# A change to a kernel

A Trainium2 kernel in raw Bass. Each change is traced through the code before it is run; then its result is given, and at the end why.

## The inputs

From the reference program:

~~~python
D_MODEL = 1024
BATCH = 1
SEQ = 512
DEPTH = 1
EPS = 1e-6
NEG_INF = -1e30
FORCE_SCORE = 1e4
N_BRANCH = 3
GMLP_WIDTH = 1024
GMLP_GROUPS = 4
GMLP_GROUP_DIM = GMLP_WIDTH // GMLP_GROUPS
GMLP_CHUNK = 128
NSA_HEADS = 16
NSA_KV_GROUPS = 4
NSA_HEAD_DIM = 64
NSA_HPG = NSA_HEADS // NSA_KV_GROUPS
NSA_Q_WIDTH = NSA_HEADS * NSA_HEAD_DIM
NSA_KV_WIDTH = NSA_KV_GROUPS * NSA_HEAD_DIM
CMP_BLOCK = 32
CMP_STRIDE = 16
CMP_HIDDEN = 256
SEL_BLOCK = 64
SEL_TOP_N = 16
WINDOW = 512
NSA_Q_CHUNK = 64
RNN_WIDTH = 1024
RNN_HEADS = 16
RNN_HEAD_DIM = RNN_WIDTH // RNN_HEADS
CONV_WIDTH = 4
LRU_C = 8.0
D_FF = -(-8 * D_MODEL // (3 * 256)) * 256
IN_SPLITS = (GMLP_WIDTH, GMLP_WIDTH, NSA_Q_WIDTH, 6 * NSA_KV_WIDTH, N_BRANCH * NSA_HEADS, RNN_WIDTH, RNN_WIDTH, N_BRANCH * D_MODEL)
D_IN = sum(IN_SPLITS)
DEPTH_2 = 2
ATT_PATTERNS = ((128, 1), (512, 4), (2048, 16))
N_ATT_GROUPS = 3
ATT_HEADS_PER_GROUP = 4
ATT_HEAD_DIM = 128
ATT_OUT = ATT_HEADS_PER_GROUP * ATT_HEAD_DIM
def setup_inputs(seed=0):
    out = dict(first_inputs(seed))
    for name, value in second_inputs(seed + 1).items():
        if name != "x":
            out[name + "_2"] = value
    return out
def setup_inputs(seed=0):
    import zlib
    import numpy as np
    out = dict(_drawn_inputs(seed))
    spreads = {}
    factors = {'gmlp_ln_g': 2.895,
     'gmlp_ln_b': 3.111,
     'nsa_pe_k': 8.0,
     'rnn_ba': 6.623,
     'rnn_bx': 4.555,
     'norm_w_2': 8.0,
     'b_ada_2': 8.0,
     'ret_gn_w_2': 8.0,
     'final_norm_w_2': 5.71}
    for name, (base, spread) in spreads.items():
        noise = np.random.default_rng([zlib.crc32(name.encode()), seed]).standard_normal(out[name].shape)
        drawn = base * np.exp(spread * noise) if base else spread * noise
        out[name] = __import__('jax').numpy.asarray(drawn.astype(out[name].dtype))
    for name, factor in factors.items():
        out[name] = (out[name] * factor).astype(out[name].dtype)
    return out
~~~

## The kernel

This version passes the check below. Parts that the changes do not touch are left out, as marked.

~~~python
import numpy as np
import concourse.bass as bass
from concourse import mybir
from contextlib import ExitStack
S = 512
D = 1024
KT = D // 128
TT = S // 128
D_FF = 2816
FT = D_FF // 128
EPS = 1e-6
NEG = -1e30
# ... lines 13 to 27 left out
R0 = 72
# ... lines 29 to 34 left out
        self.sem, self.step, self.n, self.at = sem, step, 0, {}
# ... lines 36 to 42 left out
    def by(self, *key):
        return self, self.at.get(key, 0) if Signal.counting else self.at[key]
# ... lines 45 to 47 left out
    def then_inc(self, sem, step):
        return self
    def wait_ge(self, sem, value):
        pass
# ... lines 52 to 64 left out
def f(ap):
    return ap.bitcast(F32)
# ... lines 67 to 102 left out
    def __init__(self, name, sqs, acc, before=None, by="dve"):
        self.name, self.sqs, self.acc, self.before, self.by = name, sqs, acc, before, by
# ... lines 105 to 117 left out
def program(nc, A, out):
# ... lines 119 to 126 left out
    def at(name, kb, shape, dt=F32):
        return nc.alloc_sbuf_tensor_at(name, shape, dt, offset=base + int(round(kb * 1024)))
    banks = [ctx.enter_context(nc.psum_tensor(f"bank{i}", [128, 512], F32)) for i in range(8)]
# ... lines 130 to 216 left out
    O2 = at("O2", 56, [128, KT, 512])
    n2 = [at(f"n2{i}", R0 + 104 + 2 * i, [128, 512]) for i in range(4)]
    n3 = [at(f"n3{i}", R0 + 128 + 2 * i, [128, 512]) for i in range(3)]
    hb = by_half(n3[0], n3[1], n2[0])
# ... lines 221 to 227 stand in the diff
    mB = at("mB", R0 + 95, [128, 1936])
    stat = [at(f"stat{i}", R0 + 102.625 + .5 * i, [128, 128]) for i in range(2)]
    vfB = [at(f"vfB{i}", R0 + 128 + 2 * i, [128, 512]) for i in range(2)]
    YAT = at("YAT", R0 + 104, [128, 4, 512])
# ... lines 232 to 236 left out
    rv = [(at(f"rv_hi{i}", R0 + 48 + 12 * i, [128, TT, 256], F32R), at(f"rv_lo{i}", R0 + 52 + 12 * i, [128, TT, 256], F32R)) for i in range(2)]
    rot = [at(f"rot{i}", o, [128, 512]) for i, o in enumerate((R0 + 8, R0 + 10, R0 + 32, R0 + 34))]
    aB = [(at(f"aB_hi{i}", R0 + 72 + 4 * i, [128, 512], F32R), at(f"aB_lo{i}", R0 + 74 + 4 * i, [128, 512], F32R)) for i in range(4)]
    oB = at("oB", R0 + 88, [128, TT, 256])
# ... lines 241 to 280 left out
    att_scored, att_turned, att_valued = signal("att_scored"), signal("att_turned"), signal("att_valued")
# ... lines 282 to 286 left out
    act_rot, act_att, act_ret, act_proj = signal("act_rot"), signal("act_att"), signal("act_ret"), signal("act_proj")
# ... lines 288 to 290 left out
    dve_ffn, dve_rot, dve_att, dve_ret = signal("dve_ffn"), signal("dve_rot"), signal("dve_att"), signal("dve_ret")
# ... lines 292 to 294 left out
    class Order:
        def __init__(self, e):
            self.e, self.passed = e, {}
        def wait_ge(self, *points):
            for s, value in flat(points):
                if self.passed.get(s, 0) < value:
                    self.e.wait_ge(s.sem, value)
                    self.passed[s] = value
        def nothing(self, *args, **kw):
            pass
        load_start = load_x = load_masks = load_cmp = load_gmlp = load_c = load_ada = load_x_again = nothing
        load_angles = load_dilated = load_decay = load_slab = store = wait_stores = nothing
        constants = ready_sqrt = warm = soft_begin = soft_recip = soft_z = soft_series = soft_scale = soft_end = nothing
        gained = roots_out = nothing
        square = add_square = add_pair = row_sums = row_spread = root = inverse = h_scaled = h_rounded = h_rest = nothing
        round_weights = rest_weights = tile_sums = token_sums = nothing
        cmp_pairs = cmp_zero = cmp_block = cmp_hidden = cmp_gelu = cmp_keys = cmp_values = nothing
        conv = gate_sums = gate_tanh = rec_start = rec_decay = rec_gain = rec_root = rec_scan = nothing
        keys_high = keys_low = query_split = query_rest = value_split = branch_gate = branch_gates_end = rg_gate = nothing
        gelu_u = gelu_v = keep_causal = mix_sums = mix_rows = mix_stats = mix_norm = mix_bias = mix_chunks = mix_scaled = mix_times = nothing
        twice = cmp_qk = cmp_softmax = cmp_weights = cmp_turn = qk = least = exps = weights = turn = high_part = low_part = nothing
# ... lines 316 to 322 stand in the diff
        def stream(self):
            self.src = [(A[x], i) for x in ("wa", "wb") for i in range(A[x].shape[0])]
            self.t, self.sent, self.cut, self.old = 0, 0, 0, 0
            self.slot, self.free = {}, list(ring)
            self.slot_free, self.stays = {x: [] for x in ring}, {x: True for x in ring}
# ... lines 328 to 398 left out
        def run(self, gen):
            for n in gen:
                self.tick(n or 1)
        def product(self, X, key, evac, kt=KT, singly=False):
            b = self.main.take()
            for k in range(kt):
                tile, ends = self.tile(), k == kt - 1
                names = [(*key, 0)] * ends + [("slab", tile.s)] * tile.ends + [(*key, "k", k)] * singly
                self.tile_sums(banks[b][:, :], tile, X, k, ALL, k == 0, ends, self.freed[b], names)
                if tile.ends:
                    self.slab_done(tile.s)
                if singly:
                    X.spent_k[k] = sums.by(*key, "k", k)
                if ends:
                    X.spent = sums.by(*key, 0)
                    self.freed[b] = evac(banks[b][:, :], sums.by(*key, 0), ALL)
                yield 1
        def product_t(self, X, key, width, spots, evac, tokens=lambda x, t: x[:, 128 * t:128 * t + 128]):
            per, most = 1024 // width, len(spots) - 1
            full = [t for t in range(most + 1) if t == most or spots[t][0] != spots[t + 1][0]]
            done = 0
            for k in range(KT):
                if k % per == 0:
                    s, slab, ready = self.whole()
                    hi, lo = (x[:, :, :].rearrange("p k n -> p (k n)") for x in (slab.hi, slab.lo))
                cols = slice(width * (k % per), width * (k % per) + width)
                for t, (b, c) in enumerate(spots):
                    ends = k == KT - 1 and t in full
                    slab_ends = t == most and (k % per == per - 1 or k == KT - 1)
                    names = [(*key, t)] * ends + [("slab", s)] * slab_ends
                    self.token_sums(banks[b][:, c:c + width], tokens(X.hi[k], t), tokens(X.lo[k], t), hi[:, cols], lo[:, cols],
                                    k == 0 and c == 0, ends, [on(X.h[k], ALL), ready, self.freed[b]], on(X.l[k], ALL), names)
                    if ends:
                        self.freed[b] = evac(t, b, sums.by(*key, t))
                    if slab_ends:
                        self.slab_done(s)
                    if t == most and k == KT - 1:
                        X.spent = sums.by(*key, t)
                    done += width
                    if done >= 512:
                        done -= 512
                        yield 1
        def halves(self, parts, before=None, after=None, deep=1, cuts={}, calm=False):
# ... lines 442 to 593 left out
            def evac(o, done, c):
                h = 0 if c == HALF[0] else 1
                if self.rooted[h]:
                    self.cmp_pairs(x, i, o, done, c)
                else:
                    self.unrooted[h].append(lambda: self.cmp_pairs(x, i, o, done, c))
                return [dve_cmp.by("pairs", x, i, c.start)]
# ... lines 601 to 628 left out
            def evac(o, done, c):
                self.conv(j, o, done)
                return [dve_rnn.by("conv", j, 3)]
# ... lines 632 to 664 left out
            def evac(o, done, c):
                def split():
                    for odd in range(2):
                        if gp:
                            yield 2 - odd
                        self.keys_high(gp, br, odd, o, done)
                    for odd in range(2):
                        if gp or odd == 0:
                            yield 2 if gp else 1
                        self.keys_low(gp, br, odd, o)
                self.later(split())
                return [dve_kqv.by("k", gp, br, 1)]
            return evac
        def evac_q(self, j):
            def evac(o, done, c):
                self.query_split(j, o, done)
                def rest():
                    if 3 < j < KT - 1:
                        yield 1
                    self.query_rest(j, o)
                    self.q_there[j] = True
                if 3 < j < KT - 1:
                    self.later(rest())
                else:
                    for _ in rest():
                        pass
                return [dve_kqv.by("q", j)]
            return evac
        def evac_v(self, gp):
            def evac(t, b, done):
                n = 1 if gp == 0 else 2
                self.value_split(gp, t, n, b, done)
                if gp:
                    if b not in self.main.which:
                        self.spots.append(b)
                    return [dve_kqv.by("v", gp, t)]
                self.branch_gate(t, b)
                self.spots.append(b)
                return [act_kqv.by("gate", t)]
# ... lines 704 to 717 left out
            def evac(o, done, c):
                self.rg_gate(j, o, done)
                return [act_rg.by("gelu", j)]
            return evac
        def evac_u(self, j):
            def evac(o, done, c):
                self.gelu_u(j, o, done)
                self.u_there[j] = True
                return [act_gmlp.by("u", j)]
            return evac
        def evac_vt(self, i):
            def evac(t, b, done):
                self.gelu_v(i, t, b, done)
                return [act_gmlp.by("v", i, t)]
# ... lines 732 to 833 left out
        def valued_(self, u, s, k):
# ... lines 835 to 839 left out
            ob = self.o_at
# ... lines 841 to 878 left out
            def evac(o, done, c):
                self.merge_gate(n, o, done)
                return [act_nsa.by("gb", n)]
# ... lines 882 to 908 left out
            def evac(o, done, c):
                self.merge_b(n, o, done)
                return [dve_merge.by("b", n)]
            return evac
        def evac_g(self, br, n):
            def evac(o, done, c):
                self.merge_y(br, n, o, done)
                return [act_merge.by("g", br, n)]
            return evac
        def evac_br(self, br, n):
            def evac(o, done, c):
                self.merge_branch(br, n, o, done)
                return [dve_merge.by("part", br, n)]
# ... lines 922 to 924 left out
                def evac(o, done, c):
                    point = self.norm_add(N, n, o, done, c, scale=.5)
                    self.o_evac(name, dst, n, o, c, g, [done, before])
                    here = act_o.by(name, n, c.start)
                    for h in ((0, 1) if c == ALL else (c.start // 256,)):
                        o_ready[n, h] = here
                    return [point, here]
# ... lines 932 to 975 left out
            def evac(o, done, c):
                self.to_queries(L, hh, g, o, done, c, self.q_free[hh % 2])
                return [act_att.by("q", L, hh, g, c.start), dve_att.by("q", L, hh, g, c.start)]
            return evac
        def to_k(self, L, hh, g):
            def evac(o, done, c):
                self.to_keys(L, hh, g, o, done, c, self.k_free[hh % 2])
                return [dve_att.by("k", L, hh, g, c.start)]
            return evac
        def in_rows(self, key, hi, lo, *points):
            def evac(t, b, done):
                self.rows_split(key, t, hi(slice(t - 1, t + 1)), lo(slice(t - 1, t + 1)), b, [done, points])
                return [dve_att.by(*key, t)]
            return evac
        def turned_to(self, L, hh, g, *points):
            def evac(o, done, c):
                i = self.n_vf % 2
                self.n_vf += 1
                self.v_copy(L, hh, g, i, o, [done, self.vf_free[i]])
                self.to_turn.append((g, i))
                def turn(these):
                    yield 6
                    for g, i in these:
                        b = self.tb_.take()
                        self.v_turn(L, hh, g, i, b, self.freed[b], points)
# ... lines 1001 to 1010 stand in the diff
                self.run(self.product(H, ("bv", L, hh, g), self.turned_to(L, hh, g, free)))
        def silu(self, key, dst, *points):
            def evac(o, done, c):
                self.silu2(key, dst, o, [done, points])
                return [dve_att.by(*key)]
            return evac
        def attend(self, L, hh):
            i2 = hh % 2
# ... lines 1019 to 1072 left out
            def evac(o, done, c):
                if t == 0:
                    self.rotate_first(L, r, what, o, done, self.rot_free[what])
                    return [dve_ret.by("first", L, r, what)]
                i, j = self.n_vf % 2, (self.n_vf + 1) % 2
                self.n_vf += 2
                self.rotate_second(L, r, what, i, j, o, [done, self.vf_free[i], self.vf_free[j]])
                self.vf_free[i], self.vf_free[j] = pool_ret.by("turned", L, r, what, 0), pool_ret.by("turned", L, r, what, 1)
                def parts():
                    yield 5
                    self.rotate_split(L, r, what, places, points)
                    self.rot_free[what] = dve_ret.by("split", L, r, what, 1)
                    yield 0
                self.turns.append(self.later(parts()))
                return [dve_ret.by("second", L, r, what)]
            return evac
        def retain(self, L, r):
            i2 = r % 2
# ... lines 1091 to 1119 left out
            def evac(o, done, c):
                self.proj_gate(L, what, n, o, [done, self.gB_free[n % 2]])
                return [act_proj.by("g", L, what, n)]
            return evac
        def evac_att(self, L, n, *points):
            def evac(o, done, c):
                self.proj_att(L, n, o, [done, points])
                self.gB_free[n % 2] = dve_proj.by("att", L, n)
                return [dve_proj.by("att", L, n)]
            return evac
        def evac_ret(self, L, n, W_free):
            def evac(o, done, c):
                self.proj_ret(L, n, o, done, W_free)
                self.gB_free[n % 2] = dve_proj.by("ret", L, n)
                return [dve_proj.by("ret", L, n)]
            return evac
        def evac_out(self, L, n, N, x_ready, x_free):
            def evac(o, done, c):
                self.x_out(L, n, o, c, [done, [x_free[n, h] for h in range(2)]])
                for h in ((0, 1) if c == ALL else (c.start // 256,)):
                    x_ready[n, h] = dve_proj.by("x", L, n, c.start)
                self.norm_add(N, n, XR[:, n, c], dve_proj.by("x", L, n, c.start), c)
                if L:
                    self.weighted(n, c)
                return [dve_proj.by("x", L, n, c.start)]
# ... lines 1145 to 1153 left out
        def walk(self):
# ... lines 1155 to 1168 left out
            H = self.H = Split(each(Hhi), each(Hlo), KT)
# ... lines 1170 to 1331 left out
            def evac(o, done, c):
                self.ffn_gate(n, o, done, norm_done)
                return [dve_ffn.by("gate", n)]
            return evac
        def evac_up(self, n, norm_done):
            def evac(o, done, c):
                self.ffn_up(n, o, done, norm_done)
                return [dve_ffn.by("up", n)]
            return evac
        def rotations(self, norm_done):
# ... lines 1342 to 1344 left out
            for i, (period, bits, count) in enumerate(((8192 * np.pi, 6, 9), (2 * np.pi, 10, 5), (2 * np.pi, 10, 5))):
                self.angle_turns(i, period)
                rest = period
                for _ in range(count):
# ... lines 1349 to 1351 left out
                    part = np.round(rest / unit) * unit
# ... lines 1353 to 1356 left out
        def layer(self, L, H, x_ready, x_parts, x_chain, x_slots_free, layer_free):
# ... lines 1358 to 1360 left out
            begun = self.both(x_parts,
# ... lines 1362 to 1368 left out
            self.q_free, self.k_free, self.v_free = [begun, begun], [begun, begun], [begun, begun]
            self.vf_free, self.t_free, self.p_free = [begun, begun], [begun, begun], [begun, begun]
# ... lines 1371 to 1373 left out
            for hh in range(4):
                i2 = hh % 2
                v_free = self.v_free[i2]
                if hh:
                    self.dilated_values(L, hh, H, v_free)
                for g in range(3 if hh else 0):
                    self.run(self.product(H, ("bk", L, hh, g), self.to_k(L, hh, g)))
                for g in range(0 if hh else 2, 3):
# ... lines 1382 to 1389 stand in the diff
                    self.finish(task)
                task = self.later(self.attend(L, hh))
            self.rot_free, self.dec_free = {"q": begun, "k": begun}, [begun, begun]
            self.a_free, self.af_free, self.o_free = [begun] * 4, [begun] * 2, begun
            for r in range(4):
                i2 = r % 2
                v = [t[:, :, :].rearrange("p t (g n) -> p t g n", g=2) for t in rv[i2]]
                self.run(self.product_t(H, ("rv", L, r), 256, PAIRS,
                                        self.in_rows(("rv", L, r), *(lambda t, v=x: v[:, t, :, :] for x in v), self.v_free[i2])))
                for t in range(2):
                    self.run(self.product(H, ("rk", L, r, t), self.evac_turn(L, r, "k", t, rk[i2], self.k_free[i2])))
# ... lines 1401 to 1452 left out
    SUBS = [(gp, i, pp, odd) for gp in range(2) for i in range(TT) for pp in range(2) for odd in range(2)]
    PAIRS = [(6, 0), (6, 256), (7, 0), (7, 256)]
    ROWS = slice(0, 64), slice(64, 128)
    WIDTH = (128, 256, 256, 256, 256, 256, 256, 256)
    START = [sum(WIDTH[:n]) for n in range(8)]
# ... lines 1458 to 1463 stand in the diff
    def stat_parts(i2):
# ... lines 1465 to 1473 stand in the diff
        def load_start(self):
            self.e.dma_start(par[:, :], A["par"]).then_inc(*par_in(0))
        def load_x(self, i):
            c, ks = HALF[i // 2], slice(4 * (i % 2), 4 * (i % 2) + 4)
            self.e.dma_start(XR[:, ks, c], A["x"][:, ks, c]).then_inc(*x_in[i](0))
        def load_masks(self, part):
            if part == 0:
# ... lines 1481 to 1530 left out
    class Pe(Order):
        def mm(self, o, lhs, rhs, start, stop):
            return self.e.matmul(o, lhs, rhs, start=start, stop=stop)
        def mm3(self, o, lhs, rhs, start, stop):
            self.mm(o, lhs[0], rhs[0], start, False)
            self.mm(o, lhs[0], rhs[1], False, False)
            return self.mm(o, lhs[1], rhs[0], False, stop)
        def transpose(self, o, i):
            n = i.shape[0]
            return self.e.transpose(o, i, ident[0:n, 0:n])
# ... lines 1541 to 1587 left out
        def gate_sums(self, j, what, o, tile, bank_free, names):
            x = xs[j % 3]
            self.wait_ge(tile.h, act_rnn.by("xs", j), bank_free, dve_rnn.by("xs", j), tile.l)
            self.mm3(o, (tile.hi, tile.lo), (x[0][:, :], x[1][:, :]), True, True).then_inc(*sums.named(*names))
# ... lines 1592 to 1635 left out
        def cmp_times(self, u, v, ob):
# ... lines 1637 to 1639 left out
            self.mm(banks[ob][:, 0:256], vc[:, gp, odd, :], ct[v % 2][:, :], False, True).then_inc(*valued.named(*names))
        def v_turn(self, L, hh, g, i, b, bank_free, points):
            self.wait_ge(act_att.by("v", L, hh, g), bank_free)
# ... lines 1643 to 1645 left out
        def att_qk(self, L, hh, n, b, first, final, bank_free):
            q, k, x = qB[hh % 2][0], kB[hh % 2][0], slice(128 * n, 128 * n + 128)
            half_ = 0 if hh else 256
            self.wait_ge(act_att.by("q", L, hh, 0, half_), dve_att.by("q", L, hh, 0, half_), dve_att.by("k", L, hh, 0, half_), bank_free)
# ... lines 1650 to 1658 left out
        def att_qk_dilated(self, L, hh, n, b, bank_free):
            x = slice(128 * (n - 4), 128 * (n - 4) + 128)
            for g in (1, 2):
                q, k = qB[hh % 2][g], kB[hh % 2][g]
                k_half = 0 if hh else 256
                self.wait_ge(act_att.by("q", L, hh, g, 0), dve_att.by("q", L, hh, g, 0), dve_att.by("k", L, hh, g, k_half), bank_free)
# ... lines 1665 to 1668 left out
        def att_turn(self, L, hh, x, k, b, bank_free, t_free):
            c = 0
            for g, s, have in PACKS[x]:
                for f0, y in have:
                    n = 4 * (g > 0) + y
                    self.wait_ge((dve_att if n % 2 else pool_att).by("p", L, hh, n), bank_free)
                    ins = self.transpose(banks[b][:, c:c + 128], PB[hh % 2][:, f0:f0 + 128])
# ... lines 1676 to 1686 stand in the diff
        def att_times_dilated(self, L, hh, x, k, ob, bank_free):
            i2, c = hh % 2, 0
            self.wait_ge(act_att.by("t", L, hh, x), dve_att.by("t", L, hh, x), dve_att.by("vt", L, hh, 1), dve_att.by("vt", L, hh, 2), bank_free)
            for g, r, have in PACKS[x]:
                o = dilated_sums(ob, r)
                self.mm(o, vB12[i2][:, g - 1, 0, r, :], tB[k][:, :, c:c + 128], g == 1 and r % 2 == 0, False)
                ins = self.mm(o[:, 0, :], vB12[i2][:, g - 1, 1, r, :], tB[k][:, 0, c:c + 128], False, g == 2 and r % 2 == 1)
                c += 128
            ins.then_inc(*att_valued(L, hh, x))
        def ret_qk(self, L, r, mb, b, bank_free):
            i2, n = r % 2, 512 - 128 * mb
# ... lines 1698 to 1704 left out
        def ret_av(self, L, r, n, b, bank_free):
            i2, o = r % 2, banks[b][:, 256 * (n % 2):256 * (n % 2) + 256]
# ... lines 1707 to 1716 left out
    class Act(Order):
        def put(self, o, a, func=ACT.Copy, **kw):
            return self.e.activation(o, a, func, **kw)
# ... lines 1720 to 1807 left out
        def mix_norm(self):
            self.wait_ge(dve_gmlp.by("aggr", TT - 1))
# ... lines 1810 to 1874 left out
        def to_queries(self, L, hh, g, o, done, c, free):
# ... lines 1876 to 1879 left out
            ins.then_inc(*act_att("q", L, hh, g, c.start))
        def to_keys(self, L, hh, g, o, done, c, free):
# ... lines 1882 to 1886 left out
                ins = self.put(k[:, 0, :].rearrange("p (r t) -> p r t", r=4)[:, :, c.start // 4:c.stop // 4],
                               o.rearrange("p (t r) -> p r t", r=4))
            ins.then_inc(*act_att("k", L, hh, g, c.start))
        def rows_split(self, key, t, hi, lo, b, points):
            self.wait_ge(*points)
# ... lines 1892 to 1902 stand in the diff
        def silu2(self, key, dst, o, points):
            self.wait_ge(*points)
            self.put(dst, o, ACT.Tanh, scale=.5).then_inc(*act_att(*key))
        def att_exps(self, L, hh, n):
            st, row = stat[hh % 2], PB[hh % 2][:, START[n]:START[n] + WIDTH[n]]
            self.wait_ge(dve_att.by("least", L, hh, n))
            self.put(row, row, ACT.Exp, scale=-1., bias=st[:, n:n + 1], accum_out=st[:, 8 + n:9 + n]).then_inc(*act_att("exp", L, hh, n))
        def att_join(self, L, hh):
            d = stat[hh % 2][:, 32:48].rearrange("p (o x) -> p o x", o=2)
            self.wait_ge(dve_att.by("less", L, hh))
            self.put(d, d, ACT.Exp, scale=1.0).then_inc(*act_att("joined", L, hh))
        def att_turn(self, L, hh, x, k, b, bank_free, t_free):
            c = 128 * sum(len(have) for _, _, have in PACKS[x])
            self.wait_ge(att_turned.by("p", L, hh, x), t_free)
            self.put(tB[k][:, 0, 0:c], banks[b][:, 0:c]).then_inc(*act_att("t", L, hh, x))
        def att_apart(self, L, hh, ob):
            self.wait_ge(att_valued.by(L, hh, 1), self.begun, dve_att.by("yat", L, hh - 1) if hh else None)
# ... lines 1920 to 1922 left out
            ins.then_inc(*act_att("apart", L, hh))
# ... lines 1924 to 1941 left out
        def att_split(self, L, k, free):
            self.wait_ge(dve_att.by("yat", L, k), *free)
            self.put(YShi[:, k, :], YAT[:, k, :]).then_inc(*act_proj("ya", L, k))
# ... lines 1945 to 1954 left out
    class Dve(Order):
        def tt(self, o, a, b, op):
            return self.e.tensor_tensor(o, a, b, op)
# ... lines 1958 to 1963 left out
        def rest_weights(self, s, x, k, n, by):
            if by == "dve":
                self.wait_ge(w_rounded.by(s, k))
                self.tt(x.lo[:, k:k + n, :], x.raw[:, k:k + n, :], f(x.hi[:, k:k + n, :]), ALU.subtract).then_inc(*dve_rest(s, k))
# ... lines 1968 to 1973 left out
        def gained(self, h, k):
            c = HALF[h]
            self.wait_ge(act_norm.by("raw", k, h))
            self.stt(Glo[k][:, c], XR[:, k, c], P("g_pre_mix", k), f(Ghi[k][:, c]), ALU.mult, ALU.subtract).then_inc(*dve_norm("raw", k, h))
# ... lines 1978 to 1994 left out
        def h_rest(self, N, k, c, t, shift, odd, who):
# ... lines 1996 to 1999 left out
            if shift is not None:
                self.stt(Hlo[:, k, c], t, shift, f(Hhi[:, k, c]), ALU.add, ALU.subtract).then_inc(*dve_norm("rest", N.name, k, h))
            else:
                self.tt(Hlo[:, k, c], t, f(Hhi[:, k, c]), ALU.subtract).then_inc(*dve_norm("rest", N.name, k, h))
# ... lines 2004 to 2053 left out
        def cmp_keys(self, b, bank_free):
            self.wait_ge(cmp_sums.by("key"), dve_cmp.by("zero"))
            for g in range(4):
# ... lines 2057 to 2060 left out
                self.tt(dst[:, 1, :], o, f(dst[:, 0, :]), ALU.subtract).then_inc(*dve_cmp("key", g))
        def cmp_values(self, b, bank_free):
            self.wait_ge(cmp_sums.by("value"), dve_cmp.by("zero"), act_norm.by("h", "first", KT - 1, 1), pool_norm.by("rest", "first", KT - 1, 1))
            for g in range(4):
# ... lines 2065 to 2068 left out
                self.tt(dst[:, 64:128], o, f(dst[:, 0:64]), ALU.subtract).then_inc(*dve_cmp("value low", g))
                self.wait_ge(dve_cmp.now())
                self.e.tensor_copy(vc[64 + a:96 + a, g // 2, g % 2, :], dst).then_inc(*dve_cmp("value", g))
        def conv(self, j, o, done):
# ... lines 2073 to 2081 left out
            self.tt(l[:, :], x, f(h[:, :]), ALU.subtract).then_inc(*dve_rnn("xs", j))
# ... lines 2083 to 2085 left out
        def rec_gain(self, j):
# ... lines 2087 to 2090 left out
            self.stt(x, x, 2., x, ALU.subtract, ALU.mult).then_inc(*dve_rnn("square", j))
# ... lines 2092 to 2097 left out
        def keys_low(self, gp, br, odd, o):
            self.wait_ge(act_kqv.by("k", gp, br, odd), sums.by("gate", (5, 6)[br] if gp == 0 else 7, 1))
            self.tt(KS[gp][odd][ROWS[1 - odd], br, :], o[ROWS[odd], :], f(KS[gp][odd][ROWS[odd], br, :]), ALU.subtract).then_inc(
                *dve_kqv("k", gp, br, odd))
        def query_rest(self, j, o):
            self.wait_ge(act_kqv.by("q", j))
            self.tt(Ylo[:, j, :], o, f(Yhi[:, j, :]), ALU.subtract).then_inc(*dve_kqv("q", j))
        def value_split(self, gp, t, n, b, done):
            v = VS[gp][:, t + 1 - n:t + 1, :, :, :].rearrange("p t b o n -> p (t b o) n")
            self.wait_ge(act_kqv.by("v", gp, t))
            self.tt(v[:, :, 64:128], banks[b][:, 0:256 * n].rearrange("p (x n) -> p x n", n=64), f(v[:, :, 0:64]), ALU.subtract).then_inc(
                *dve_kqv("v", gp, t))
        def branch_gates_end(self):
            self.wait_ge(act_kqv.by("gate", TT - 1))
# ... lines 2112 to 2126 left out
        def mix_norm(self):
# ... lines 2128 to 2130 left out
            for t in range(TT):
                self.ts(VT[:, t, :], VT[:, t, :], aggr[:, t, 0:1], rstd[:, t:t + 1], ALU.subtract, ALU.mult).then_inc(*dve_gmlp("normed", t))
# ... lines 2133 to 2135 left out
        def mix_scaled(self, n, b):
            self.wait_ge(gmlp_sums.by("mixed", n), dve_gmlp.by("bias", n))
            self.stt(mix[n % 2][:, :, :], banks[b][:, :].rearrange("p (c t) -> p c t", c=TT), P("ln_g", n),
                     mt[n % 2][:, :].unsqueeze(1).broadcast_to([128, TT, 128]), ALU.mult, ALU.add).then_inc(*dve_gmlp("mixed", n))
# ... lines 2140 to 2142 left out
        def cmp_softmax(self, gp, i, b):
# ... lines 2144 to 2155 left out
            self.tt(c, c, mx.unsqueeze(2).broadcast_to([128, 8, 32]), ALU.subtract).then_inc(*dve_nsa("cmp less", gp, i))
# ... lines 2157 to 2187 left out
        def low_part(self, key, src, hi, lo):
            self.wait_ge(act_nsa.by("high", *key))
            self.tt(lo, src, f(hi), ALU.subtract).then_inc(*dve_nsa("low", *key))
# ... lines 2191 to 2212 left out
        def merge_split(self, br, k, free):
            src = (U, RG)[br]
            self.wait_ge(act_merge.by("y", br, k))
            self.tt(Ylo[:, k, :], src[:, k, :], f(Yhi[:, k, :]), ALU.subtract).then_inc(*dve_merge("y", br, k))
        def merge_branch(self, br, n, o, done):
# ... lines 2218 to 2221 left out
            self.stt(tmp[:, :], G2[n % 2][:, :], 1., o, ALU.add, ALU.mult).then_inc(*dve_merge("part", br, n))
            self.wait_ge(dve_merge.now())
            self.tt(M[:, n, :], M[:, n, :], tmp[:, :], ALU.add).then_inc(*dve_merge("m sum", br, n))
            if br:
                self.wait_ge(act_merge.by("m", n))
                self.tt(MSlo[:, n, :], M[:, n, :], f(MShi[:, n, :]), ALU.subtract).then_inc(*dve_merge("m", n))
# ... lines 2228 to 2236 left out
        def first_gated(self, i):
# ... lines 2238 to 2242 left out
            self.tt(Flo[:, i, :], f2[i][:, :], f(Fhi[:, i, :]), ALU.subtract).then_inc(*dve_ffn("f", i))
# ... lines 2244 to 2247 left out
        def ffn_up(self, n, o, done, norm_done):
# ... lines 2249 to 2252 left out
            self.tt(Flo[:, n, :], f2[i][:, :], f(Fhi[:, n, :]), ALU.subtract).then_inc(*dve_ffn("f", n))
# ... lines 2254 to 2265 left out
        def angle_part(self, part):
            self.wait_ge(dve_rot.now())
            self.stt(ang[:, :], ang_n[:, :], -part, ang[:, :], ALU.mult, ALU.add).then_inc(*dve_rot("part", dve_rot.n))
# ... lines 2269 to 2273 left out
        def to_queries(self, L, hh, g, o, done, c, free):
            hi, lo = qB[hh % 2][g]
            self.wait_ge(act_att.by("q", L, hh, g, c.start))
            for part, bs_, x, ys in query_places(g, c):
                ins = self.tt(queries(lo, g, part, bs_), tokens(o, g, x, ys), f(queries(hi, g, part, bs_)), ALU.subtract)
            ins.then_inc(*dve_att("q", L, hh, g, c.start))
        def to_keys(self, L, hh, g, o, done, c, free):
            self.wait_ge(act_att.by("k", L, hh, g, c.start))
            k = kB[hh % 2][g]
            if g == 0:
                ins = self.tt(k[:, 1, c], o, f(k[:, 0, c]), ALU.subtract)
            else:
                hi, lo = (k[:, i, :].rearrange("p (r t) -> p r t", r=4)[:, :, c.start // 4:c.stop // 4] for i in range(2))
                ins = self.tt(lo, o.rearrange("p (t r) -> p r t", r=4), f(hi), ALU.subtract)
            ins.then_inc(*dve_att("k", L, hh, g, c.start))
# ... lines 2289 to 2294 stand in the diff
            self.tt(lo, banks[b][:, :].rearrange("p (s n) -> p s n", s=TT), f(hi), ALU.subtract).then_inc(*dve_att("vt", L, hh, g))
        def silu2(self, key, dst, o, points):
            self.wait_ge(act_att.by(*key))
            self.stt(dst, dst, 1., o, ALU.add, ALU.mult).then_inc(*dve_att(*key))
        def att_least(self, L, hh, n, b, first, p_free):
            i2, w = hh % 2, WIDTH[n]
            dst, mk, a = PB[i2][:, START[n]:START[n] + w], mB[:, START[n]:START[n] + w], stat[i2][:, n:n + 1]
# ... lines 2302 to 2309 left out
        def att_join(self, L, hh):
# ... lines 2311 to 2313 left out
            for x in range(2):
                y = st[:, 32 + 32 * x:64 + 32 * x].rearrange("p (k x y) -> p k x y", k=2, x=4)
                self.wait_ge(act_att.by("exp", L, hh, 7))
# ... lines 2317 to 2324 left out
            self.tt(d, A_.unsqueeze(1).broadcast_to([128, 2, 8]), mine[:, :, 0, :], ALU.subtract).then_inc(*dve_att("less", L, hh))
        def att_weights(self, L, hh):
            i2 = hh % 2
            st, A_, L_, F_ = stat_parts(i2)
            mine, d, e_ = st[:, 0:32].rearrange("p (o k x) -> p o k x", o=2, k=2), st[:, 32:48], st[:, 48:64]
            self.wait_ge(act_att.by("joined", L, hh))
# ... lines 2331 to 2342 left out
        def att_turn(self, L, hh, x, k, b, bank_free, t_free):
            c = 128 * sum(len(have) for _, _, have in PACKS[x])
            self.wait_ge(act_att.by("t", L, hh, x))
            self.tt(tB[k][:, 1, 0:c], banks[b][:, 0:c], f(tB[k][:, 0, 0:c]), ALU.subtract).then_inc(*dve_att("t", L, hh, x))
        def att_add(self, L, hh, r, ob):
            self.wait_ge(att_valued.by(L, hh, 3), act_att.by("apart", L, hh))
# ... lines 2349 to 2354 left out
        def att_out(self, L, hh):
            self.wait_ge(dve_att.now(), dve_att.by("za", L, hh))
            self.tt(YAT[:, hh, :], YAT[:, hh, :], tmpB[:, :], ALU.mult).then_inc(*dve_att("yat", L, hh))
# ... lines 2358 to 2362 left out
        def rotate_second(self, L, r, what, i, j, o, points):
            self.wait_ge(*points)
            self.tt(vfB[i][:, :], o, sin[:, :], ALU.mult).then_inc(*dve_ret("sine", L, r, what))
            self.tt(vfB[j][:, :], o, cos[:, :], ALU.mult).then_inc(*dve_ret("second", L, r, what))
        def rotate_split(self, L, r, what, places, points):
            for t in range(2):
                self.wait_ge(act_ret.by("split", L, r, what, t))
                self.tt(places[t][1][:, :], rot[(0 if what == "q" else 2) + t][:, :], f(places[t][0][:, :]), ALU.subtract).then_inc(
                    *dve_ret("split", L, r, what, t))
        def ret_decay(self, L, r, mb, b, af_free, a_free):
# ... lines 2373 to 2376 left out
            self.tt(aB[mb][1][:, 0:n], a[:, 0:n], f(aB[mb][0][:, 0:n]), ALU.subtract).then_inc(*dve_ret("a", L, r, mb))
# ... lines 2378 to 2383 left out
        def ret_aggr(self, L, r):
            st, ag = rstats[:, 0:24].rearrange("p (t n) -> p t n", t=TT), rstats[:, 24:32].rearrange("p (t n) -> p t n", t=TT)
            rs = rstats[:, 32:36]
            self.wait_ge(dve_ret.by("stats", L, r, TT - 1))
# ... lines 2388 to 2392 left out
            self.wait_ge(dve_ret.now(), act_ret.by("o", L, r, TT - 1))
            for t in range(TT):
                self.ts(oB[:, t, :], oB[:, t, :], ag[:, t, 0:1], rs[:, t:t + 1], ALU.subtract, ALU.mult).then_inc(*dve_ret("normed", L, r, t))
# ... lines 2396 to 2402 left out
        def proj_ret(self, L, n, o, done, W_free):
# ... lines 2404 to 2408 left out
            self.tt(WSlo[n], MB[n][:, :], f(WShi[n]), ALU.subtract).then_inc(*dve_proj("w", L, n))
        def att_split(self, L, k, free):
            self.wait_ge(act_proj.by("ya", L, k))
            self.tt(YSlo[:, k, :], YAT[:, k, :], f(YShi[:, k, :]), ALU.subtract).then_inc(*dve_proj("ya", L, k))
        def ret_split(self, L, k, free):
            self.wait_ge(act_proj.by("yr", L, k))
            self.tt(RSlo[:, k, :], ZR[k][:, :], f(RShi[:, k, :]), ALU.subtract).then_inc(*dve_proj("yr", L, k))
# ... lines 2416 to 2422 left out
    class Pool(Order):
        def rest_weights(self, s, x, k, n, by):
            if by == "pool":
                self.wait_ge(w_rounded.by(s, k))
                self.e.tensor_tensor(x.lo[:, k:k + n, :], x.raw[:, k:k + n, :], f(x.hi[:, k:k + n, :]), ALU.subtract).then_inc(*w_rest(s, k))
# ... lines 2428 to 2431 left out
        def h_rest(self, N, k, c, t, shift, odd, who):
            h = c.start // 256
            if who == "pool":
                self.wait_ge(act_norm.by("shifted" if shift is not None else "h", N.name, k, h))
                self.e.tensor_tensor(Hlo[:, k, c], t, f(Hhi[:, k, c]), ALU.subtract).then_inc(*pool_norm("rest", N.name, k, h))
# ... lines 2437 to 2448 left out
        def out_split(self, u, v):
# ... lines 2450 to 2453 left out
            self.e.tensor_tensor(Ylo[y], ov[v % 2][:, :, :], f(Yhi[y]), ALU.subtract).then_inc(*pool_nsa("y", v))
        def att_weights(self, L, hh):
            i2 = hh % 2
# ... lines 2457 to 2461 left out
        def rotate_second(self, L, r, what, i, j, o, points):
            a, b_ = rot[0:2] if what == "q" else rot[2:4]
            self.wait_ge(dve_ret.by("sine", L, r, what))
            self.e.tensor_tensor(a[:, :], a[:, :], vfB[i][:, :], ALU.subtract).then_inc(*pool_ret("turned", L, r, what, 0))
            self.wait_ge(dve_ret.by("second", L, r, what))
            self.e.tensor_tensor(b_[:, :], b_[:, :], vfB[j][:, :], ALU.add).then_inc(*pool_ret("turned", L, r, what, 1))
# ... lines 2468 to 2508 left out
def layout(i):
    w = i["w_in"][0]
    at = np.cumsum([0, 1024, 1024, 1024] + [256] * 6 + [48, 1024, 1024, 3072]).tolist()
# ... lines 2512 to 2521 left out
    part = lambda x, n: tiles(x[:, 128 * n:128 * n + 128])
# ... lines 2523 to 2532 left out
    for n, x in ((0, "a"), (2, "c")):
        seq += [np.stack([tiles(wm[n]).reshape(8, 8, 128, 128), tiles(br[x]).reshape(8, 8, 128, 128)], 1).reshape(128, 128, 128)]
    wf = i["w_ffn_in"][0]
    seq += [tiles(i["w_o"][0])]
    seq += [np.stack([tiles(wf[:, a:a + 2816]).reshape(22, 8, 128, 128) for a in (0, 2816)], 1).reshape(352, 128, 128)]
    seq += [tiles(i["w_ffn_out"][0])]
    wa_ = slabs(np.concatenate(seq))
    wbs = []
    for l in range(2):
        w = i["w_in_2"][l]
        at = np.cumsum([0, 1536, 1536, 1536, 512] + [1024] * 6).tolist()
        qa, ka, va, za, qr, kr, vr, zr, ga, gr = (tiles(w[:, a:b]).reshape(-1, 8, 128, 128) for a, b in zip(at, at[1:]))
# ... lines 2545 to 2551 stand in the diff
        pr = tiles(i["w_proj_ret_2"][l]).reshape(8, 8, 128, 128)
        wbs += [np.concatenate([ga, pa], 1), np.concatenate([gr, pr], 1), tiles(i["w_out_2"][l])]
    wb_ = slabs(np.concatenate([x.reshape(-1, 128, 128) for x in wbs]))
    par = [i["g_pre_mix"], i["g_post_mix"], i["g_pre_ffn"], i["g_post_ffn"], i["gmlp_ln_g"], i["gmlp_ln_b"],
# ... lines 2556 to 2602 left out
def kernel(**inputs):
# ... lines 2604 to 2609 left out
    for name, a in layout({k: _np.asarray(v) for k, v in inputs.items()}).items():
        arrays[f"in_{name}"] = a
        args[name] = nc.dram_tensor(f"in_{name}", a.shape, _mybir.dt.from_np(a.dtype), kind="ExternalInput").ap()
# ... lines 2613 to 2617 left out
~~~

## The check

Each version is built for the chip and then run in the instruction-level simulator with its race detector on. The run must end, and the outputs must be finite and agree with the reference within bounds. A version can fail by a data race, a semaphore race, a deadlock, NaN or inf, wrong values, a read of memory that it has not written, or a refusal by the build. The simulator fills memory that was never written with NaN and refuses most reads of bytes that still belong to an earlier tile.

## Change 1, to the kernel above

~~~diff
--- before.py
+++ after.py
@@ -221,7 +221,7 @@
     qB = [[(at(f"qB_hi{i}{g}", R0 + 12 * i + 4 * g, [128, 512], F32R), at(f"qB_lo{i}{g}", R0 + 12 * i + 4 * g + 2, [128, 512], F32R))
            for g in range(3)] for i in range(2)]
     kB = [[at(f"kB{i}{g}", R0 + 24 + 12 * i + 4 * g, [128, 2, 512], F32R) for g in range(3)] for i in range(2)]
-    vB = [(at(f"vB_hi{i}", R0 + 48 + 12 * i, [128, TT, 128], F32R), at(f"vB_lo{i}", R0 + 50 + 12 * i, [128, TT, 128], F32R)) for i in range(2)]
+    vN = [at("vN0", R0 + 108, [128, 8, 2, TT, 128], F32R), at("vN1", R0 + 48, [128, 4, 2, TT, 128], F32R)]
     vB12 = [at(f"vB12{i}", R0 + 52 + 12 * i, [128, 2, 2, TT, 128], F32R) for i in range(2)]
     tB = [at(f"tB{i}", R0 + 72 + 4 * i, [128, 2, 512], F32R) for i in range(2)]
     PB = [at(f"PB{i}", R0 + 80 + 7.5 * i, [128, 1920]) for i in range(2)]
@@ -316,7 +316,7 @@
         times = cmp_times = out_high = out_add = out_split = merge_gate = merge_b = merge_y = merge_branch = merge_split = nothing
         ada_begin = ada_row = ada_end = o_evac = o_times = x_add = raw_evac = ffn_gate = ffn_up = first_gated = nothing
         angle_begin = angle_turns = angle_part = angle_end = nothing
-        to_queries = to_keys = rows_split = v_copy = v_turn = silu2 = att_qk = att_qk_dilated = att_least = att_exps = nothing
+        to_queries = to_keys = rows_split = near_split = v_copy = v_turn = silu2 = att_qk = att_qk_dilated = att_least = att_exps = nothing
         att_join = att_weights = att_turn = att_times_near = att_times_dilated = att_apart = att_add = att_out = nothing
         rotate_first = rotate_second = rotate_split = ret_qk = ret_decay = ret_av = ret_stats = ret_aggr = ret_turn = nothing
         att_split = ret_split = proj_gate = proj_att = proj_ret = x_out = weighted = final = nothing
@@ -1001,10 +1001,16 @@
                         self.vf_free[i] = att_turned.by("v", L, hh, g)
                         self.freed[b] = [dve_att.by("vt", L, hh, g)]
                     yield 0
-                if g != 1:
+                if g == 2:
                     self.turns.append(self.later(turn(self.to_turn)))
                     self.to_turn = []
                 return [act_att.by("v", L, hh, g)]
+            return evac
+        def evac_near(self, L, *points):
+            def evac(t, b, done):
+                for x in range(2):
+                    self.near_split(L, t, x, b, [done, points])
+                return [dve_att.by("vn", L, t, 1)]
             return evac
         def dilated_values(self, L, hh, H, free):
             for g in (1, 2):
@@ -1382,8 +1388,9 @@
                     self.run(self.product(H, ("bq", L, hh, g), self.to_q(L, hh, g)))
                 if hh == 0:
                     self.dilated_values(L, hh, H, v_free)
-                self.run(self.product(H, ("bv", L, hh, 0), self.turned_to(L, hh, 0, v_free)))
-                self.run(self.product(H, ("za", L, hh), self.silu(("za", L, hh), YAT[:, hh, :], begun)))
+                    self.run(self.product_t(H, ("vn", L), 512, [(b, 0) for b in (2, 3, 6, 7)], self.evac_near(L, begun)))
+                near_done = att_valued.by(L, 0, 3) if hh > 1 else None
+                self.run(self.product(H, ("za", L, hh), self.silu(("za", L, hh), YAT[:, hh, :], begun, near_done)))
                 while self.turns:
                     self.finish(self.turns.pop(0))
                 if task:
@@ -1458,6 +1465,7 @@
     NEAR = [(0, s, [(START[s] + WIDTH[s] - 128, s)] + ([(START[s + 1], s + 1)] if s < 3 else [])) for s in range(4)]
     PACKS = [[NEAR[0], NEAR[2]], [NEAR[1], NEAR[3]]]
     PACKS += [[(g, r, [(START[4 + r] + 128 * (g - 1), r)]) for r in (r0, r0 + 1) for g in (1, 2)] for r0 in (0, 2)]
+    NEAR_AT = (7, 3)
     def sub(u):
         slot = u % 3
         return [small[:, 4 * (3 * a + slot):4 * (3 * a + slot) + 4] for a in range(3)]
@@ -1465,9 +1473,12 @@
         st = stat[i2]
         return st, st[:, 96:104], st[:, 104:112], st[:, 112:120]
     def value_rows(hh, g):
-        if g == 0:
-            return vB[hh % 2][0][:, :, :], vB[hh % 2][1][:, :, :]
         return vB12[hh % 2][:, g - 1, 0, :, :], vB12[hh % 2][:, g - 1, 1, :, :]
+    def near_values(hh, part, s):
+        x = hh // 2
+        return vN[x][:, NEAR_AT[x] * (hh % 2), part, s, :]
+    def near_pair(x, part, s):
+        return vN[x][:, 0:NEAR_AT[x] + 1:NEAR_AT[x], part, s, :]
     def dilated_sums(b, r):
         return banks[b][:, :].rearrange("p (s n) -> p s n", s=2)[:, :, 128 * (r % 2):128 * (r % 2) + 128]
     class Sp(Order):
@@ -1676,11 +1687,11 @@
                     c += 128
             ins.then_inc(*att_turned("p", L, hh, x))
         def att_times_near(self, L, hh, x, k, ob, bank_free):
-            i2, c = hh % 2, 0
-            self.wait_ge(act_att.by("t", L, hh, x), dve_att.by("vt", L, hh, 0), bank_free, dve_att.by("t", L, hh, x))
+            c = 0
+            self.wait_ge(act_att.by("t", L, hh, x), dve_att.by("vn", L, TT - 1, 1), bank_free, dve_att.by("t", L, hh, x))
             for g, s, have in PACKS[x]:
                 n, y = 128 * len(have), have[0][1]
-                ins = self.mm3(banks[ob][:, 128 * y:128 * y + n], (vB[i2][0][:, s, :], vB[i2][1][:, s, :]),
+                ins = self.mm3(banks[ob][:, 128 * y:128 * y + n], (near_values(hh, 0, s), near_values(hh, 1, s)),
                                (tB[k][:, 0, c:c + n], tB[k][:, 1, c:c + n]), x == 0 and s == 0, x == 1 and s == 3)
                 c += n
             ins.then_inc(*att_valued(L, hh, x))
@@ -1892,11 +1903,12 @@
             self.put(hi, banks[b][:, :].rearrange("p (t g n) -> p t g n", t=2, g=2)).then_inc(*act_att(*key, t))
         def v_copy(self, L, hh, g, i, o, points):
             self.wait_ge(*points)
-            if g == 0:
-                self.put(vfB[i][:, :], o).then_inc(*act_att("v", L, hh, g))
-            else:
-                self.put(vfB[i][:, :].rearrange("p (r t) -> p r t", r=4), o.rearrange("p (t r) -> p r t", r=4)).then_inc(
-                    *act_att("v", L, hh, g))
+            self.put(vfB[i][:, :].rearrange("p (r t) -> p r t", r=4), o.rearrange("p (t r) -> p r t", r=4)).then_inc(
+                *act_att("v", L, hh, g))
+        def near_split(self, L, t, x, b, points):
+            self.wait_ge(*points)
+            self.put(near_pair(x, 0, t), banks[b][:, 256 * x:256 * x + 256].rearrange("p (h n) -> p h n", h=2)).then_inc(
+                *act_att("vn", L, t, x))
         def v_turn(self, L, hh, g, i, b, bank_free, points):
             self.wait_ge(att_turned.by("v", L, hh, g), *points)
             self.put(value_rows(hh, g)[0], banks[b][:, :].rearrange("p (s n) -> p s n", s=TT)).then_inc(*act_att("vt", L, hh, g))
@@ -2289,6 +2301,10 @@
         def rows_split(self, key, t, hi, lo, b, points):
             self.wait_ge(act_att.by(*key, t))
             self.tt(lo, banks[b][:, :].rearrange("p (t g n) -> p t g n", t=2, g=2), f(hi), ALU.subtract).then_inc(*dve_att(*key, t))
+        def near_split(self, L, t, x, b, points):
+            self.wait_ge(act_att.by("vn", L, t, x))
+            self.tt(near_pair(x, 1, t), banks[b][:, 256 * x:256 * x + 256].rearrange("p (h n) -> p h n", h=2), f(near_pair(x, 0, t)),
+                    ALU.subtract).then_inc(*dve_att("vn", L, t, x))
         def v_turn(self, L, hh, g, i, b, bank_free, points):
             hi, lo = value_rows(hh, g)
             self.wait_ge(act_att.by("vt", L, hh, g))
@@ -2545,7 +2561,7 @@
         for h in range(4):
             kq, v = [x[h::4] for x in (ka, qa)], va[h::4]
             v = [v[1:3]]
-            wbs += (v + kq if h else kq + v) + [va[h:h + 1], za[h:h + 1]]
+            wbs += (v + kq if h else kq + v + [va.reshape(3, 4, 8, 128, 128)[0].transpose(1, 0, 2, 3)]) + [za[h:h + 1]]
         for h in range(4):
             wbs += [vr[2 * h:2 * h + 2].transpose(1, 0, 2, 3)] + [x[2 * h:2 * h + 2] for x in (kr, qr, zr)]
         pa = tiles(i["w_proj_attn_2"][l]).reshape(8, 4, 128, 128)
~~~

### Trace

**1. The hunks.**
- `vB` (two hi/lo pairs) becomes `vN`: `vN0` at R0+108, `[128,8,2,TT,128]`; `vN1` at R0+48, `[128,4,2,TT,128]`.
- `near_split` joins the no-op list.
- `turned_to` schedules turns only at `g == 2`; `evac_near` is added.
- In `layer`, head 0 runs one `product_t` of width 512 on banks 2, 3, 6, 7; the per-head `bv` g=0 product goes; `za` gains `near_done`.
- `NEAR_AT`, `near_values` and `near_pair` are added, and `value_rows` loses g=0.
- PE `att_times_near` reads `near_values` and waits for `dve_att.by("vn", L, TT - 1, 1)`.
- Act `v_copy` loses its g=0 arm; Act and Dve gain `near_split`.
- `layout` moves the four g=0 value matrices to head 0.

**2. Bytes of `vN`.** One outer index is 2·4·128·4 = 4096 bytes. `vN0` spans R0+108 to R0+140, but indices 0 and 7 alone are touched: R0+108..112 and R0+136..140. `vN1` spans R0+48..64, with indices 0 and 3 touched: R0+48..52 and R0+60..64, exactly the old `vB` places. `vB12` holds 52..60 and 64..72, so the touched blocks are disjoint from it. R0+140 is 212 KiB above `base`. The Trainium skill's SBUF page gives 224 KiB active and about 208 after descriptor scratch. `base`, and whether the scratch is reserved, are in left-out lines, so the total cannot be formed. Printed tensors reach R0+134 (`n3`). A refusal stays possible, as does a hidden tenant of R0+136..140.

**3. Does the strided pair hit the right heads?** `near_pair(0)` slices `0:8:7`, indices 0 and 7; `near_pair(1)` slices `0:4:3`, indices 0 and 3. Both give `[128,2,128]`, matching 256 columns viewed as `(h n)`, h=2. The reader takes `x = hh // 2`, index `NEAR_AT[x] * (hh % 2)`: head 0 at 0, head 1 at 7, head 2 at 0 of `vN1`, head 3 at 3. Columns `256*x` hold heads 2x and 2x+1. These agree. Step 7·1024 = 7168 elements fits the 16-bit field.

**4. Weight order.** Head 0 is now k (3), q (3), v g=1,2 (2), then `va.reshape(3,4,8,128,128)[0].transpose(1,0,2,3)`, shape (8 k, 4 heads). Since `va[h::4]` picks index 4g+h, group 0 is `va[0:4]`. The code consumes kq, `dilated_values`, `vn`, `za`: the same order. Eight products of eight tiles precede `vn`, 64 tiles, so it starts on a slab edge when each slab has 1024 columns. In `product_t`, `per` = 2: k=0 uses columns 0..511, k=1 512..1023, k=2 opens a new slab, and k=7 closes the fourth. Four slabs replace four. Later heads read v, k, q, za, as laid out.

**5. `product_t` on four banks.** `most` = 3; adjacent spots differ in bank, so `full` = [0,1,2,3]. Start is `k == 0 and c == 0`, true for each bank's first group; end is k=7. A 512-column fp32 output is one bank exactly. Bank t gets tokens 128t..128t+127 in partitions and heads in columns. The old transpose also produced token rows and dimension columns, so the PE stationary operand `[128,128]` keeps its meaning.

**6. Can another group land in those banks midway?** `dilated_values` queues a `turn` that yields 6 and then does `b = self.tb_.take()`, so it fires inside the 32 yields of `product_t`. If `tb_` held 2, 3, 6 or 7, the transpose would destroy a partial sum. The definitions of `main` and `tb_` are left out. The attention task of head 0 starts only afterwards, so score and output banks are idle. The odd choice 2, 3, 6, 7 fits banks other than those of `main` and `tb_`, but no printed line proves it.

**7. Act to Dve handoff.** Act issues x=0 then x=1 for tile t, each incrementing `act_att("vn", L, t, x)`; the first waits on `[done, points]`, with points `begun`. Dve waits for the matching Act point and writes lo. Bank release is `dve_att.by("vn", L, t, 1)`, the last Dve read, which itself follows the last Act read. PE waits for `("vn", L, 3, 1)`, the eighth increment, which covers all hi and lo parts. The bytes are written before the first read.

**8. Two readers of one bank.** While Dve reads columns 0..255 after Act x=0, Act may read columns 256..511 of the same bank, same partitions. The Trainium skill's PSUM page says ScalarE and VectorE reads collide even on disjoint columns. This is a real exposure on silicon. Whether the detector reports a read against a read is not shown. The kernel's `norm_add` and `o_evac` both take `o` with the same `done` and return `[point, here]`, two separate points, which hints at two readers of one bank in the checked version, though their bodies are left out. No byte is written there, so no ordinary race exists.

**9. `YAT` over head 0's values.** `YAT[:, 2, :]` is R0+108..110 and `YAT[:, 3, :]` R0+110..112, both inside `vN0` index 0. Their first writer is Act `silu2`, with points `begun, near_done`; `near_done` is `att_valued.by(L, 0, 3)` for hh 2 and 3. Head 0's near reads are x = 0 and 1, increments before x = 3 on an in-order matmul queue. Does that wait risk deadlock? The head 0 task is finished before head 1's is queued, so those matmuls precede the `za` product of head 2 on PE. Dve waits for Act's silu. Head 1's values at R0+136 are not under `YAT`. A None point for hh 0 and 1 is accepted, as `att_apart` passes one too.

**10. Reuse at the other edges.** `rv[0]` covers 48..56 and `rv[1]` 60..68, gated by `self.v_free[i2]`, which `attend` should last set for heads 2 and 3. Head 2 reads slot 48..52 and head 3 slot 60..64, the same parity as before. In layer 1 the writes at 108..112 wait for `begun`, the point that already guards `YAT` there. For R0+136..140 the contents of `begun` are unseen.

**11. Removed g=0 turns.** `turn` at g=2 takes `[(1,i),(2,i')]` and resets `to_turn`. Nothing printed still asks for `("vt", L, hh, 0)` or `value_rows(hh, 0)`; `att_times_dilated` waits only for g 1 and 2. `vf_free` still alternates, released after each turn.

**12. Weighing.** Every printed link of layout, index, semaphore and lifetime agrees. The riskiest new access is the early write of R0+108..112 under `YAT`; `near_done = att_valued.by(L, 0, 3)` closes it. Remaining doubt lies in R0+136..140, the banks of `tb_`, and simultaneous bank reads. None is shown to fail, so a pass is forecast, with a race as the likeliest alternative.

Verdict before the run: it passes the check (chance of passing: 72 in 100).

### Result

The version failed with a data race.

~~~text
PsumBankConflict: PSUM bank conflict (core 0): DVE READ(bank2) and the earlier Activation READ(bank2) both use PSUM bank 2, partitions 0-31, and nothing orders them: the earlier instruction is Activation instruction #946 and engine DVE is only synchronized with Activation instructions through #945.
Prior Instruction I-17530 : ACT Activation out=[dt.float32r@vN1_226_set:[[4096, 128], [3072, 2], [1, 128]]] in=[dt.float32@bank2_set+256:[[512, 128], [1, 256]], 0, 1, 0] func=ActivationFunctionType.Copy  update:S[act_att]++1
Current Instruction I-21198 : DVE TensorTensor wait:S[act_att]>=16 out=[dt.float32r@vN0_225_set+512:[[8192, 128], [7168, 2], [1, 128]]] in=[dt.float32@bank2_set:[[512, 128], [1, 256]], dt.float32@vN0_225_set:[[8192, 128], [7168, 2], [1, 128]]] op=AluOpType.subtract  update:S[dve_att]++1
~~~

## Trying a fix

Step 8 found this fault. In bank 2, Dve's read of columns 0..255, released by `act_att` >= 16, meets Activation instruction #946 reading columns from +256; DVE is synchronized only through #945. Both Dve halves must wait for Act's second read, `("vn", L, t, 1)`.

~~~diff
--- before.py
+++ after.py
@@ -2303,5 +2303,5 @@
             self.tt(lo, banks[b][:, :].rearrange("p (t g n) -> p t g n", t=2, g=2), f(hi), ALU.subtract).then_inc(*dve_att(*key, t))
         def near_split(self, L, t, x, b, points):
-            self.wait_ge(act_att.by("vn", L, t, x))
+            self.wait_ge(act_att.by("vn", L, t, 1))
             self.tt(near_pair(x, 1, t), banks[b][:, 256 * x:256 * x + 256].rearrange("p (h n) -> p h n", h=2), f(near_pair(x, 0, t)),
                     ALU.subtract).then_inc(*dve_att("vn", L, t, x))
~~~

Act reads both halves of a tile's bank before Dve reads either, and the next tile uses another bank. Act's second half waits for no Dve point of the same tile, so no cycle arises, and no count or byte changes. The bank's release still follows Dve's last read. The remaining risk is a second fault that this one hid: a `tb_` bank among 2, 3, 6, 7, or a tenant of R0+136..140. Neither is shown, so a pass is likelier. Chance of passing: 77 in 100.

The patched version passed the check.

The run confirms that waiting for Act's second read ends the conflict and that no second fault stops the check; the patched version was not run on a chip. The patch cures the fault and gives up only the overlap of Dve's first half with Act's second. "Both Dve halves must wait" is too strong: Act's second read could instead have waited for Dve's first. The printed `rows_split` needs no such change.

## Why change 1 failed

The deciding rule, in the check's message and on the Trainium skill's PSUM page, is that two engines may not use one bank and the same 32-partition quadrant unordered, even when both only read and their columns differ. Before the change, `v_turn` had one Act read of the bank, and Dve waited for it. A chip would be harmed too when the reads overlap: that page reports `PSUM_COLLISION` and wrong data for readers (this kernel on a chip: not run).

The trace in hindsight. Step 8 found the exact pair and then let it go. It wrote "Whether the detector reports a read against a read is not shown" and leaned on `norm_add` and `o_evac`, whose bodies are left out, as a hint that two readers are tolerated. The check names a data race as a failure, and the PSUM page includes reads against reads, so the exposure should have decided the forecast.

The printed passing code pointed the same way. Act `rows_split` takes the whole bank in one instruction per `t`, and Dve waits for that one read.

Step 7 is right that the bytes are written before they are read, but it checked only data flow and bank release. Step 12 called none of the doubts "shown to fail", although step 8 had shown the missing order. Its claim that every printed semaphore link agrees is false for the same reason, and the early write under `YAT` was not the riskiest new access.

To carry over. When a PSUM evacuation is split into several ScalarE reads of one bank and the same 32-partition quadrant, check that VectorE's first access to that bank and quadrant waits for the last of them, or that some other wait orders each pair, because reads of disjoint columns in one bank and quadrant still conflict.
